# A change to a kernel

A Trainium2 kernel in raw Bass. Each change is traced through the code before it is run; then its result is given, and at the end why.

## The inputs

From the reference program:

~~~python
D_MODEL = 1024
BATCH = 1
SEQ = 256
DEPTH = 1
CHUNK = 64
N_MEM = 256
EPS = 1e-6
NEG_INF = -1e30
N_NORMS = 6
BRANCH_DIM = D_MODEL // 2
N_BRANCH = 3
HEAD_DIM = 64
A_Q_HEADS = BRANCH_DIM // HEAD_DIM
A_KV_HEADS = 2
A_GROUP = A_Q_HEADS // A_KV_HEADS
A_Q_DIM = A_Q_HEADS * HEAD_DIM
A_KV_DIM = A_KV_HEADS * HEAD_DIM
WINDOW = 128
WINDOW_CHUNKS = WINDOW // CHUNK
ATT_BLOCK = 128
SGU_CHUNK = 128
SGU_GROUPS = 4
SGU_DIM = BRANCH_DIM
SGU_GROUP_DIM = SGU_DIM // SGU_GROUPS
POOL_WINDOWS = (2, 4, 8, 16)
POOL_GROUPS = 4
POOL_DIM = BRANCH_DIM
POOL_GROUP_DIM = POOL_DIM // POOL_GROUPS
IN_SIZES = (A_Q_DIM, A_KV_DIM, A_KV_DIM, SGU_DIM, SGU_DIM, POOL_DIM, N_BRANCH * D_MODEL)
IN_DIM = A_Q_DIM + 2 * A_KV_DIM + 2 * SGU_DIM + POOL_DIM + N_BRANCH * D_MODEL
MEM_HEADS = 4
MEM_HEAD_DIM = 128
MEM_DIM = MEM_HEADS * MEM_HEAD_DIM
D_FF = 4 * D_MODEL
DEPTH_2 = 2
N_A = DEPTH_2 // 2
N_B = DEPTH_2 - N_A
N_HEADS = D_MODEL // HEAD_DIM
N_META = 16
BLOCK = 128
CONV_WIDTH = 3
def setup_inputs(seed=0):
    out = dict(first_inputs(seed))
    for name, value in second_inputs(seed + 1).items():
        if name != "x":
            out[name + "_2"] = value
    return out
def setup_inputs(seed=0):
    import zlib
    import numpy as np
    out = dict(_drawn_inputs(seed))
    spreads = {}
    factors = {'attn_sinks': 8.0,
     'norm_mix_g_2': 5.196,
     'norm_ffn_g_2': 4.959,
     'ffn_conv_b_2': 8.0,
     'rw_w1_2': 8.0,
     'rw_w2_2': 8.0,
     'rw_a0_2': 4.356,
     'rw_a1_2': 4.645,
     'rw_a2_2': 4.725,
     'rw_lnx_g_2': 64.0,
     'rw_lnx_b_2': 64.0,
     'kv_norm_g_2': 26.658,
     'final_norm_g_2': 8.082}
    for name, (base, spread) in spreads.items():
        noise = np.random.default_rng([zlib.crc32(name.encode()), seed]).standard_normal(out[name].shape)
        drawn = base * np.exp(spread * noise) if base else spread * noise
        out[name] = __import__('jax').numpy.asarray(drawn.astype(out[name].dtype))
    for name, factor in factors.items():
        out[name] = (out[name] * factor).astype(out[name].dtype)
    return out
~~~

## The kernel

This version passes the check below. Parts that the changes do not touch are left out, as marked.

~~~python
from contextlib import ExitStack
from dataclasses import dataclass
import numpy as np
import concourse.bass as bass
from concourse import mybir
ALU = mybir.AluOpType
ACT = mybir.ActivationFunctionType
F32 = mybir.dt.float32
AX_X = mybir.AxisListType.X
P = 128
D = 1024
KT = D // P
S = 256
META = 16
L = S + META
RING = 8
BLK = 8 * P
# ... lines 18 to 20 left out
GB = 4
N_QKV, N_SU, N_SV, N_PC, N_GATE = 6, 4, 4, 4, 24
N_IN = N_QKV + N_SU + N_SV + N_PC + N_GATE
FF = 4096 // P
F2 = 2816 // P
# ... lines 26 to 32 left out
FIRST = {}
_n = 0
for _name, _count in STREAM:
    FIRST[_name] = _n
# ... lines 37 to 46 left out
N_COLS = _n
CH = 64
# ... lines 49 to 81 left out
    at, n = {}, 0
    for k, v in parts.items():
        at[k] = (n, n + v.shape[1])
        n += v.shape[1]
    return np.concatenate([np.asarray(v, np.float32) for v in parts.values()], axis=1), at
CONSTS, CONST_AT = shape_constants()
# ... lines 88 to 106 left out
    def wait(self, eng, name, it=None):
# ... lines 108 to 111 left out
        self.sem, self.at, n = sem, {}, 0
# ... lines 113 to 115 left out
    def wait(self, eng, name, n=1):
        eng.wait_ge(self.sem, self.at[name] + n)
@dataclass
class Seven:
    first: int
    t: int
    groups: list
    banks: tuple
    place: dict
    i0: int
    n: int
    off: int
    own: bool
    pair0: int = 0
    group0: int = 0
    sums0: int = 0
    def block(self, i, g=0):
        return self.first + 2 * (len(self.groups) * i + g)
    def pair(self, i):
        return self.pair0 + i - self.i0
    def group(self, i, g):
        return self.group0 + len(self.groups) * (i - self.i0) + g
class Space:
    def __init__(self, tensor, width):
        self.t, self.width, self.at = tensor, width, 0
# ... lines 141 to 152 left out
def program(nc, stream, x_t, mem_t, meta_t, cols_d, consts_d, sinks_d, ws_t, b_sp, w_pool,
            w1_d, a1_d, g1_d, w2_d, a2_d, g2_d, out_t):
    with ExitStack() as ctx:
        def sem(name):
            return ctx.enter_context(nc.semaphore(name))
# ... lines 158 to 162 left out
        rs = ctx.enter_context(nc.sbuf_tensor("rs", [P, L], F32))
        width = (212863 // 4) - (RING * BLK + CONSTS.shape[1] + N_COLS + KT * L + 64 + L) - 16
        width -= width % 8
        arena = ctx.enter_context(nc.sbuf_tensor("arena", [P, width], F32))
        ps = ctx.enter_context(nc.psum_tensor("ps", [P, 8, 512], F32))
# ... lines 168 to 175 left out
        def over(a, n):
            return a.unsqueeze(1).to_broadcast([P, n, a.shape[1]])
# ... lines 178 to 220 left out
        XSUM = {"down": [arena[:, a:a + 2048].rearrange("p (k t) -> p k t", k=FF // 2)
                         for a in (sums_at, sums_at + 2048, free_at)]}
        WSUM = {"down": [arena[:, a:a + 2048].rearrange("p (n k m) -> p n k m", n=4, k=4)
                         for a in (free_at + 2048, keys_at)]}
        QUADS = {"down": [arena[:, 512 * i:512 * (i + 1)].rearrange("p (n t) -> p n t", n=4) for i in range(2)]}
        ld_c, ld_x, ld_m, ld_s = sem("ld_consts"), sem("ld_x"), sem("ld_mem"), sem("ld_small")
        landed = [sem(f"landed{i}") for i in range(RING)]
        used = sem("blocks_used")
# ... lines 229 to 232 left out
        ev = {}
        for name in ("qfirst", "qkvs", "gate", "branch", "out", "mem_k", "mem_v", "mem_q", "up", "down"):
            ev[name] = sem("ev_" + name)
        sqd, summed, rooted, normed = sem("squared"), sem("summed"), sem("rooted"), sem("normed")
# ... lines 237 to 241 left out
        mm_s, mm_m, mm_p, mm_n, mm_t, mm_tc, mm_o, mm_y = [sem("mem_" + s) for s in (
            "scores", "max", "exp", "norm", "turned", "turned_copied", "out", "done")]
# ... lines 244 to 250 left out
        halves, normed0, up_sq = sem("half_blocks_used"), sem("mem_normed"), sem("up_squared")
        merged_done = sem("merged_done")
        stored, passed = sem("stored"), sem("passed")
        NORM = {n: i + 1 for i, n in enumerate(
            ["mem", "in", "sgu", "out", "hm", "ym", "hf", "yf",
             "r1", "f1", "kv", "f2", "fin"])}
# ... lines 257 to 266 stand in the diff
            n_sums += sums
        def product_at(y, i, p, more=1):
            bank, at = y.place[p]
            return ps[:, y.banks[i % 2] + bank, at * y.t:(at + more) * y.t]
# ... lines 271 to 277 stand in the diff
            eng.wait_ge(landed[b % RING], v if it is None else it * 16 + v)
        two = Space(arena, width)
        ar = two.take(2, KT, L)
        bk = two.take(2, KT, L)
        kkn, r_y = ar[:, 0], ar[:, 1]
        bb, k2 = bk[:, 0], bk[:, 1]
        vv, gg = two.take(KT, L), two.take(KT, L)
        lw_at = two.at
        lw = two.take(KT, L)
        s16a, s16b = two.take(L), two.take(L)
        chunk_at = two.at
        hnp = two.take(KT, L + 1)
        assert two.at <= lora_at
        two.at = 4 * KT * L
        tw, ta, tg0, tg1 = two.take(L), two.take(L), two.take(L), two.take(L)
        two.at = lora_at
        w1s, a1s, g1s = two.take(KT, 64), two.take(KT, 64), two.take(KT, 160)
        w2s, a2s = two.take(D), two.take(D)
        g2s, g2t = two.take(D), two.take(D)
        assert two.at <= sq_at
        xx = two.take(KT, L)
        xm = [two.take(KT, L) for _ in range(3)]
        two.at = lora_at
        cum = two.take(KT, L)
        assert two.at <= lora_at + KT * (64 + 64 + 160)
        epre, ep = lw, xm[0]
        two.at = lora_at + KT * (64 + 64 + 160) + 4 * D + 4 * KT * L
        en = two.take(KT, L)
        dec = two.take(KT, NC)
        two.at = chunk_at
        gram = [two.take(KT, 2, 2 * CH) for _ in range(NC)]
        low = [two.take(KT, 2, CH) for _ in range(2)]
        uv = [two.take(KT, 2, CH) for _ in range(2)]
        akv = [two.take(KT, CH) for _ in range(2)]
        rhs_ = two.take(KT, CH)
        states = [two.take(KT, CH) for _ in range(2)]
        tmt = [two.take(KT, CH) for _ in range(NC)]
        two.at = lw_at
        tm = [two.take(KT, CH) for _ in range(2)]
        ysb = [two.take(KT, CH) for _ in range(2)]
        assert two.at <= lw_at + KT * L
        three = Space(arena, width)
        hf = three.take(KT, L)
        sqb = three.take(KT, L)
        cu = three.take(4, L)
        act2 = three.take(F2, L)
        hq = three.take(KT, L)
        kT, vT, qT, oT = [three.take(KT, L) for _ in range(4)]
        uu = three.take(4, L)
        at = KT * L * 3 + 4 * L + F2 * L
        XSUM["ffn"] = [arena[:, at + n * F2 // 2 * (L // 2):at + (n + 1) * F2 // 2 * (L // 2)].rearrange(
            "p (k t) -> p k t", k=F2 // 2) for n in range(3)]
        at += 3 * F2 // 2 * (L // 2)
        WSUM["ffn"] = [arena[:, at + 2048 * n:at + 2048 * (n + 1)].rearrange("p (n k m) -> p n k m", n=4, k=4)
                       for n in range(2)]
        assert at + 4096 <= KT * L * 7 + 4 * L + F2 * L
        act2_at = KT * L * 2 + 4 * L
        act2_4 = arena[:, act2_at:act2_at + F2 * L].rearrange("p (k b t) -> p k b t", k=F2 // 2, b=2)
        at = KT * L * 7 + 4 * L + F2 * L
        QUADS["ffn"] = [arena[:, at + 2 * L * n:at + 2 * L * (n + 1)].rearrange("p (n t) -> p n t", n=4)
                        for n in range(2)]
# ... lines 339 to 344 stand in the diff
        def x_summed_quarters(name):
            t = XSUM[name]
            return t if len(t) == 4 else (t[0], t[1], x_quarters(name)[1], t[2])
        four = Space(arena, width)
        ZW = L + (L - P) + META
# ... lines 350 to 352 left out
        assert four.at <= KT * L * 2 + 4 * L + F2 * L
        ZC = [0, L, L + L - P]
        for name in ("rw_r", "rw_k", "rw_v", "lora", "exp_kk", "exp_rk", "rw_o", "ffa_up", "ffa_down",
                     "sb_k", "sb_v", "sb_q", "sb_o", "ffb_up", "ffb_down"):
            ev[name] = sem("ev_" + name)
        ld_l = sem("ld_lora")
        mixed, mix_part, gated, centred_sq = sem("mixed"), sem("mixed_slices"), sem("gated"), sem("centred_squares")
# ... lines 360 to 384 left out
        res_sq, res_scaled, sq_added = sem("res_squared"), sem("res_scaled"), sem("squares_added")
        conv_done = sem("conv_summed")
        hq_scaled, final = sem("queries_scaled"), sem("final_slices")
        k_staged, k_z, k_vt, k_vk, k_abs, k_exp, k_ln, k_zr, k_l1, k_l, k_sfx, k_arg, k_w, k_o, k_od = [
# ... lines 389 to 392 left out
        def gps(n, w=L):
            return ps[:, n, 0:w]
        def second_sync(sp):
            for i in range(4):
                sp.wait_ge(final, i + 1)
                sp.dma_start(out_t[:, 2 * i:2 * i + 2, :], hf[:, 2 * i:2 * i + 2, META:L]).then_inc(stored, 16)
            sp.wait_ge(stored, 16 * 4)
        def second_tensor(pe, mm, tiles, total):
# ... lines 401 to 413 left out
            pe.wait_ge(rooted, 9)
# ... lines 415 to 458 left out
            tiles("rw_v", FIRST["rw_v"], 8, xm[2], L)
# ... lines 460 to 471 left out
            from_heads(s16a, "exp_kk", 16)
            pe.wait_ge(ev["exp_kk"], GB + 24)
            pe.sem_inc(ev["exp_rk"], GB)
            from_heads(s16b, "exp_rk")
            pe.sem_inc(ev["rw_o"], GB)
# ... lines 477 to 483 stand in the diff
                pe.wait_ge(res_sq, 8 * i + 8)
                mm(gps(bank), const("mean"), sqb[:, 7, :], False, True).then_inc(summed, 1)
# ... lines 486 to 493 stand in the diff
            ffn("ffa", 0, "rw_o")
# ... lines 495 to 519 stand in the diff
            x_of = {1: b11, 2: b21, 3: b22, 4: t4, 5: t1, 6: t2, 7: t3}
            lead, end = [{y.place[p][0]: p for p in order} for order in (ORDER[::-1], ORDER)]
# ... lines 522 to 527 stand in the diff
                    a11, a12, a21, a22 = w_quarters(b)
                    w_of = {1: a11, 2: a12, 3: s4, 4: a22, 5: s1, 6: s2, 7: s3}
                    arrived(pe, b)
                    arrived(pe, b + 1)
                    if i == y.i0:
                        pe.wait_ge(x_summed, y.sums0 + {"down": g + 1, "ffa_down": 2 * g + 2, "ffb_down": 2 * g + 2
                                                        }.get(name, SHARED.get(name, 1)))
                    for p in ORDER:
                        if p in (6, 7, 3):
                            pe.wait_ge(w_summed, done + {6: 2, 7: 3, 3: 4}[p])
                        bank = y.place[p][0]
                        for l in range(n):
                            last = mm(product_at(y, i, p), w_of[p][:, l, :], x_of[p][:, 4 * g + l, :],
                                      g == 0 and l == 0 and p == lead[bank],
                                      g == len(y.groups) - 1 and l == n - 1 and p == end[bank])
                        if g == len(y.groups) - 1 and p in (6, 4, 2):
                            last.then_inc(products, 1)
                    last.then_inc(used, 2)
        def keep_first_product(act, name, i):
            y = SEVEN[name]
            act.wait_ge(products, 3 * y.pair(i) + (1 if y.place is SPLIT else 3))
            if i >= 2:
                act.wait_ge(ev[name], y.off + 2 * (i - 1))
            nc.scalar.copy(QUADS[name][i % 2][:, 0, :], product_at(y, i, 1)).then_inc(p1_kept, 1)
        def weight_sums(dve, tt, name, i, g):
            y = SEVEN[name]
            b, done = y.block(i, g), 4 * y.group(i, g)
            a11, a12, a21, a22 = w_quarters(b)
            s1, s2, s3, s4 = [WSUM[name][y.group(i, g) % 2][:, x] for x in range(4)]
            arrived(dve, b)
            arrived(dve, b + 1)
            if b - 4 >= y.block(y.i0) or not y.own:
                dve.wait_ge(used, b - 2)
            tt(s1, a21, a22, ALU.add).then_inc(w_summed, 1)
            dve.wait_ge(w_summed, done + 1)
            tt(s2, s1, a11, ALU.subtract).then_inc(w_summed, 1)
            tt(s3, a11, a21, ALU.subtract).then_inc(w_summed, 1)
            dve.wait_ge(w_summed, done + 2)
            tt(s4, a12, s2, ALU.subtract).then_inc(w_summed, 1)
        def x_sums(link, tt, name, at=slice(None)):
            b11, b12, b21, b22 = [x[:, at, :] for x in x_quarters(name)]
            t1, t2, t3, t4 = [x[:, at, :] for x in x_summed_quarters(name)]
            link(tt(t1, b12, b11, ALU.subtract))
            link(tt(t2, b22, t1, ALU.subtract))
            tt(t3, b22, b12, ALU.subtract)
            tt(t4, b21, t2, ALU.subtract).then_inc(x_summed, 1)
        def seven_vector(dve, tt, name, quads, then=None):
            y = SEVEN[name]
            work = [(name, i, g) for i in range(y.i0, y.n) for g in range(len(y.groups))]
            if then:
                work.append((then, SEVEN[then].i0, 0))
            for at, (_, i, g) in enumerate(work):
                if at + 1 < len(work):
                    weight_sums(dve, tt, *work[at + 1])
                if g == 0 and at and at < len(work) - bool(then):
                    quads(i - 1)
            quads(y.n - 1)
        def chunk_tensor(pe, mm):
            pairs = [(q, p) for q in range(KT) for p in range(2)]
# ... lines 587 to 589 left out
            def grams(c):
                for hq in range(2):
                    if c == 0 and hq == 0:
                        pe.wait_ge(scan_fed, 1)
                    if c:
                        pe.wait_ge(gram_masked, 4 * (c - 1) + 2 * hq + 2)
# ... lines 596 to 683 left out
            def gain(c):
# ... lines 685 to 839 left out
        def load_lora(act):
            for dst, src in ((w1s, w1_d), (a1s, a1_d), (g1s, g1_d), (w2s[0:64, :], w2_d), (a2s[0:64, :], a2_d),
                             (g2s, g2_d[0:P, :]), (g2t[0:32, :], g2_d[P:160, :])):
                act.dma_start(dst, src).then_inc(ld_l, 16)
        def second_scalar(act, link, f, root, squares_of_res):
# ... lines 845 to 854 left out
            for j in range(24):
# ... lines 856 to 864 left out
                n, src = j % 8, gps(4 + j % GB)
                if j < 8:
                    ins = f(lw[:, n, :], src, ACT.Sigmoid, bias=col("w0", n))
                elif j < 16:
                    ins = f(bb[:, n, :], src, ACT.Sigmoid, bias=col("a0", n))
# ... lines 870 to 872 left out
            for j in range(8):
                act.wait_ge(used, FIRST["rw_v"] + j + 1)
                cp(vv[:, j, :], gps(j % GB)).then_inc(ev["rw_v"], 1)
            chunk_scalar(act)
            dve2.wait(act, "var")
            f(s16a[0:16, :], s16a[0:16, :], ACT.Sqrt).then_inc(y_root, 1)
            for n in range(KT):
# ... lines 880 to 903 stand in the diff
            def pair(m, it=None):
                for s in (2 * m, 2 * m + 1):
                    add = (lambda v: v) if it is None else (lambda v: it * 8 + v)
                    addp = (lambda v: v) if it is None else (lambda v: it * 4 + v)
                    act.wait_ge(ev[name + "_up"], add(GB + s + 1))
                    act.wait_ge(ffm, addp(m0 + m + 1))
                    if it is None:
                        sc, bi = cols[:, wc + s:wc + s + 1], cols[:, bc + s:bc + s + 1]
                    else:
                        sc, bi = cols[:, bass.ds(it * 8 + (wc + s), 1)], cols[:, bass.ds(it * 8 + (bc + s), 1)]
                    f(cu[:, s % 4, :], uu[:, s % 4, :], ACT.Identity, scale=sc, bias=bi).then_inc(ffc, 1)
                act.wait_ge(conv_done, add(layer * 2 * F2 + 2 * m + 1))
                f(cu[:, (2 * m) % 4, :], cu[:, (2 * m) % 4, :], ACT.Silu).then_inc(ffs, 1)
            with act.Fori(0, 5) as it:
                for m in range(4):
                    pair(m, it)
            for m in (20, 21):
                pair(m)
        def chunk_scalar(act):
            f, cp = nc.scalar.activation, nc.scalar.copy
            def turn(c):
# ... lines 925 to 938 left out
                for p in range(2):
                    s_ = HALF[1 - p]
                    cp(uv[c % 2][s_, :, p, :], ps[s_, 5, :].rearrange("p (q j) -> p q j", q=KT)).then_inc(v_copied, 1)
# ... lines 942 to 978 left out
        def second_vector(dve, link, v, tt, stt, ts, inverse_root, residual, normed_to, take):
# ... lines 980 to 1023 left out
            def heads_times(dst, src, name, mm0, op=ALU.mult, ext=None):
                for n in range(KT):
                    dve.wait_ge(head_mm, mm0 + n + 1)
                    tt(dst[:, n, :], src[:, n, :], gps(4 + n % GB), op).then_inc(ev[name], 1)
# ... lines 1028 to 1034 left out
            tt(bb, bb, en, ALU.mult)
# ... lines 1036 to 1054 left out
            heads_times(kkn, kkn, "exp_kk", 16)
            heads_times(r_y, vv, "exp_rk", 24)
            dve.wait_ge(lnx, 8)
            dve.wait_ge(ev["exp_rk"], GB + 8)
            for i in range(4):
                c = slice(2 * i, 2 * i + 2)
# ... lines 1061 to 1076 stand in the diff
                p1, u2, u3, u4 = [q[:, n, :] for n in range(4)]
                e, o = [[res[:, 2 * i + r, h * y.t:(h + 1) * y.t] for h in range(2)] for r in range(2)]
                pr = lambda p: product_at(y, i, p)
                def add_squares(j):
                    dve.wait_ge(res_sq, 8 * which + j)
                    return tt(sqb[:, 0, :], sqb[:, 0, :], sqb[:, j - 1, :], ALU.add)
                dve.wait_ge(p1_kept, y.pair(i) + 1)
                tt(u2, p1, pr(6), ALU.add)
                link(tt(o[0], o[0], p1, ALU.add))
                dve.wait_ge(products, 3 * y.pair(i) + 2)
                tt(u3, u2, pr(7), ALU.add)
                tt(o[1], o[1], u2, ALU.add)
                link(tt(e[0], e[0], pr(4), ALU.add))
                tt(e[0], e[0], u3, ALU.add)
                link(tt(e[1], e[1], u3, ALU.add))
                dve.wait_ge(products, 3 * y.pair(i) + 3)
                tt(e[1], e[1], pr(5), ALU.add).then_inc(ev[name], 1)
                link(tt(o[1], o[1], pr(5), ALU.add))
                tt(o[0], o[0], pr(2), ALU.add)
                if i:
                    link(add_squares(2 * i))
                dve.wait_ge(used, y.block(i + 1))
                tt(o[1], o[1], pr(3), ALU.add).then_inc(ev[name], 1)
                if i == 3:
                    add_squares(7).then_inc(sq_added, 1)
                elif i:
                    link(add_squares(2 * i + 1))
                if queries:
                    dve.wait_ge(ev[name], 2 * i + 2)
                    for j in (2 * i, 2 * i + 1):
# ... lines 1107 to 1128 stand in the diff
            inverse_root(13, L)
            dve.wait_ge(res_scaled, 8 * 4)
            for i in range(4):
                part = hf[:, 2 * i:2 * i + 2, META:L]
                tt(part, part, over(rs[:, META:L], 2), ALU.mult).then_inc(final, 1)
        def ffn_vector(dve, link, tt, stt, name, layer):
            b = FIRST[name + "_up"]
            wc = COLS["conv_w"] + layer * 3 * 2 * F2
            dve.sem_inc(ffm, 2)
            def pair(m, it=None):
                add = (lambda x: x) if it is None else (lambda x: it * 8 + x)
# ... lines 1140 to 1146 stand in the diff
                        at = wc + tap * 2 * F2 + s
                        w = cols[:, at:at + 1] if it is None else cols[:, bass.ds(it * 8 + at, 1)]
                        c = cu[:, s % 4, back:L]
                        ins = stt(out=c, in0=uu[:, s % 4, 0:L - back], scalar=w, in1=c, op0=ALU.mult,
                                  op1=ALU.add)
                        if back == 1:
                            link(ins)
                        else:
                            ins.then_inc(conv_done, 1)
                dve.wait_ge(conv_done, add(layer * 2 * F2 + 2 * m + 2))
                dve.wait_ge(ffs, addp(layer * F2 + m + 1))
                dst = act2[:, m, :] if it is None else act2[:, bass.ds(it * 4 + m, 1), :]
                tt(dst, cu[:, (2 * m) % 4, :], cu[:, (2 * m + 1) % 4, :], ALU.mult).then_inc(ffm, 1)
            with dve.Fori(0, 5) as it:
                link.enter(it, 10)
                for m in range(4):
                    pair(m, it)
                dve.wait_ge(ffm, it * 4 + (layer * (2 + F2) + 2 + 4))
                x_sums(link, tt, name + "_down", bass.ds(it * 2, 2))
                link.leave(5)
            weight_sums(dve, tt, name + "_down", 0, 0)
            for m in (20, 21):
                pair(m)
            dve.wait_ge(ffm, layer * (2 + F2) + 2 + F2)
            x_sums(link, tt, name + "_down", slice(10, 11))
        def chunk_vector(dve, link, v, tt, cpv):
# ... lines 1173 to 1175 left out
            def grams(c):
                for hq in range(2):
                    dve.wait_ge(gram_ready, 2 * c + hq + 1)
                    for p in range(2):
                        tt(gram[c][:, 4 * hq:4 * hq + 4, p, :],
                           ps[:, 4 + 2 * hq + p, :].rearrange("p (q j) -> p q j", q=4),
                           over(const("causal" if c else "causal0"), 4), ALU.mult).then_inc(gram_masked, 1)
# ... lines 1183 to 1193 left out
            def grow_y(c, m):
# ... lines 1195 to 1197 left out
                tt(ysb[c % 2], blocks(2 * (c % 2)), over(const(f"level{m}"), KT), ALU.mult).then_inc(y_masked[c % 2], 1)
# ... lines 1199 to 1212 left out
            def gain(c):
# ... lines 1214 to 1285 left out
        def stick_vector(dve, t, it, v, tt, stt, ts, cpv):
# ... lines 1287 to 1313 left out
            if t >= 2:
                u = t - 2
                unit(dve, k_o, u, it)
                dst = oT[:, u, :] if it is None else oT[:, bass.ds(it * 2 + u, 1), :]
                if it is not None:
                    take_wait(dve)
                cpv(dst, ps[:, 6, 0:L]).then_inc(k_od, 1)
        def second_gpsimd(pool, link, g):
            pool.wait_ge(zeroed, 1)
            pool.wait_ge(ev["sb_v"], GB + KT)
            for u in range(2):
                stage_keys(g, u, slice(u, u + 1))
            pool.wait_ge(ev["sb_q"], GB + KT)
# ... lines 1327 to 1334 left out
        def stage_queries(g, b, at):
            g.tensor_copy(qst[:, b:b + 1, :], qT[:, at, :]).then_inc(k_staged, 1)
# ... lines 1337 to 1342 left out
        block = ctx.enter_context(nc.Block())
        @block.sync
        def _(sp):
# ... lines 1346 to 1348 left out
            def in_order(b0, b1):
                turns = (b1 - b0) // RING
                with sp.Fori(0, turns) as i:
                    for b in range(b0, b0 + RING):
                        sp.wait_ge(used, i * RING + (b - RING + 1))
                        sp.dma_start(ring[:, b % RING, :], stream[bass.ds(i * RING + b, 1)].rearrange(
                            "o p c -> p (o c)")).then_inc(landed[b % RING], 16)
                for b in range(b0 + turns * RING, b1):
                    sp.wait_ge(used, b - RING + 1)
                    sp.dma_start(ring[:, b % RING, :], stream[b]).then_inc(landed[b % RING], 16)
            def in_pairs(name):
                y = SEVEN[name]
                per = len(y.groups)
                for i in range(4):
                    for g in range(per):
                        for r in range(2):
                            b = y.block(i, g) + r
                            sp.wait_ge(used, b - RING + 1)
# ... lines 1367 to 1376 left out
        def _(pe):
            def mm(out, lhs, rhs, start=True, stop=True):
                return nc.tensor.matmul(out, lhs, rhs, start=start, stop=stop)
            def tiles(name, b0, n, rhs, t, j0=0, norm=None, bank0=0, after=None):
                e = ev[name]
                def body(s, it=None):
                    b, j = b0 + s, j0 + s
                    arrived(pe, b, it)
                    pe.wait_ge(e, j + 1 if it is None else it * RING + (j + 1))
                    for k in range(KT):
                        if callable(norm) and s == 0:
                            norm(k)
                        elif norm and s == 0:
                            slice_done(norm_part, normed, norm, k)
                        last = mm(ps[:, bank0 + j % GB, 0:t], ring[:, b % RING, k * P:(k + 1) * P], rhs[:, k, :],
                                  k == 0, k == KT - 1)
                    last.then_inc(used, 1)
                turns = n // RING if n >= 2 * RING else 0
                head = n - turns * RING
                for s in range(head):
                    body(s)
                    if s == 0 and after:
                        after()
                if turns:
                    with pe.Fori(0, turns) as it:
                        for s in range(head, head + RING):
                            body(s, it)
            def slice_done(part, whole, which, k):
                if k in (0, 2, 4):
                    pe.wait_ge(part, 3 * which[0] + k // 2 + 1)
                elif k == 6:
                    pe.wait_ge(whole, which[1])
# ... lines 1409 to 1416 left out
            tiles("qfirst", FIRST["in"], 1, hu, S, bank0=4, norm=lambda k: pe.wait_ge(x_scaled, k // 2 + 1))
# ... lines 1418 to 1421 left out
            pe.wait_ge(rooted, 1)
# ... lines 1423 to 1428 left out
            pe.wait_ge(rooted, 2)
# ... lines 1430 to 1452 left out
            pe.wait_ge(rooted, 3)
# ... lines 1454 to 1496 left out
            for u in range(24):
# ... lines 1498 to 1506 left out
                last.then_inc(used if u % 2 else halves, 1)
# ... lines 1508 to 1520 left out
            pe.wait_ge(rooted, 4)
# ... lines 1522 to 1535 left out
            pe.wait_ge(rooted, 5)
# ... lines 1537 to 1542 left out
            for j in range(4):
# ... lines 1544 to 1549 left out
                last.then_inc(used, 1 if j < 3 else 5)
# ... lines 1551 to 1567 left out
            def mem_out(hh, j0, j1):
                for j in range(j0, j1):
# ... lines 1570 to 1576 left out
                    if hh and j % 2:
                        last.then_inc(used, 1)
# ... lines 1579 to 1585 left out
            def up_half(j, hh):
# ... lines 1587 to 1594 left out
                if hh:
                    last.then_inc(used, 1)
# ... lines 1597 to 1610 left out
            def total_hf():
                pe.wait_ge(rooted, 7)
# ... lines 1613 to 1615 left out
            pe.sem_inc(ev["up"], GB)
            tiles("up", FIRST["up"] + UH, FF - UH, h, S, j0=UH, after=total_hf)
            pe.wait_ge(ev["up"], GB + FF)
# ... lines 1619 to 1623 left out
        def _(act):
            link = Chain(act, act_chain)
            f = nc.scalar.activation
            def root(bank, t, scale=1.0, which=0):
                act.wait_ge(summed, which)
                f(rs[:, 0:t], ps[:, bank, 0:t], ACT.Sqrt, bias=eps_c, scale=scale).then_inc(rooted, 1)
# ... lines 1630 to 1638 left out
            for dst, src in ((sink_sb, sinks_d), (wst, ws_t), (wpl, w_pool), (bsp[0:1, :], b_sp),
                             (res[:, :, 0:META], meta_t)):
                act.dma_start(dst, src).then_inc(ld_s, 16)
            b = FIRST["in"]
            for j in range(4, 18):
# ... lines 1644 to 1646 left out
                act.wait_ge(used, b + j + 1)
# ... lines 1648 to 1657 left out
            for j in range(8):
                act.wait_ge(used, b + 18 + j + 1)
# ... lines 1660 to 1671 left out
            with act.Fori(0, 2) as it:
                for s in range(8):
                    act.wait_ge(used, it * 8 + (b + 26 + s + 1))
# ... lines 1675 to 1691 left out
            def squares_of_y(name, n, t, g, sc, sqv=None, ybuf=None, n0=0, seven=False):
                for j in range(n):
                    if seven and j % 2 == 0:
                        keep_first_product(act, name, j // 2)
                    act.wait_ge(ev[name], j + 1 if seven else GB + j + 1)
# ... lines 1697 to 1705 left out
            def squares_of_res(dst, src, done, n0, per=1):
                for i in range(4):
                    act.wait_ge(done, n0 + per * (i + 1))
                    f(dst[:, 2 * i:2 * i + 2, :], src[:, 2 * i:2 * i + 2, :], ACT.Square).then_inc(
# ... lines 1710 to 1712 left out
            def square(dst, src):
                f(dst, src, ACT.Square).then_inc(tail_act.sem, 1)
# ... lines 1715 to 1720 left out
            def keep_keys(j):
                act.wait_ge(used, b + j + 1)
# ... lines 1723 to 1751 left out
            def root_ym(hh):
                act.wait_ge(summed, 6 + hh)
                f(rs[:, HALVES[hh]], ps[:, 6 + hh, 0:P], ACT.Sqrt, bias=eps_c).then_inc(rooted, 1)
# ... lines 1755 to 1773 left out
            def relu(s, it=None, bank=None):
                add = (lambda n: n) if it is None else (lambda n: it * 8 + n)
                act.wait_ge(used, add(b + s + 1))
                act.wait_ge(up_sq, add(s + 1))
                f(tmp[:, s % 4, :], ps[:, s % GB if bank is None else bank, 0:S], ACT.Relu).then_inc(ev["up"], 1)
# ... lines 1779 to 1787 left out
        def _(dve):
# ... lines 1789 to 1791 left out
            def inverse_root(which, t):
                dve.wait_ge(rooted, which)
                link(v.reciprocal(rs[:, 0:t], rs[:, 0:t]))
            def residual(which, t, x, yv, up=None):
                dve.wait_ge(yg_done, up)
# ... lines 1797 to 1801 left out
                dve.wait_ge(res_up, 4 * up)
            def normed_to(dst, which, t, n):
                inverse_root(which, t)
                for i in range(4):
                    part = dst[:, 2 * i:2 * i + 2, :]
                    tt(part, part, over(rs[:, 0:t], 2), ALU.mult).then_inc(norm_part if i < 3 else normed, 1)
# ... lines 1808 to 1817 left out
            for i in range(4):
                c = slice(2 * i, 2 * i + 2)
                tt(h[:, c, :], hu[:, c, :], over(rs[:, 0:S], 2), ALU.mult).then_inc(norm_part if i < 3 else normed, 1)
            for j in range(4):
                dve.wait_ge(used, FIRST["in"] + j + 1)
                tt(qkv[:, j, :], ps[:, 4 + j, 0:S], rs[:, 0:S], ALU.mult).then_inc(ev["qfirst"], 1)
# ... lines 1824 to 1830 left out
            tt(memn, memn, over(rs[:, 0:S], KT), ALU.mult).then_inc(normed0, 1)
# ... lines 1832 to 1863 left out
            dve.wait_ge(rooted, 3)
            link(v.reciprocal(rs[:, 0:S], rs[:, 0:S]))
            tt(sv, sv, over(rs[:, 0:S], 4), ALU.mult).then_inc(arms_dve.sem, 1)
# ... lines 1867 to 1879 left out
            for u in range(24):
                n, br = u // 3, u % 3
                if u % 2:
                    dve.wait_ge(used, FIRST["branch"] + u // 2 + 1)
# ... lines 1884 to 1896 left out
            def take(name, b, n, dst, t, per=1):
                for j in range(n):
                    dve.wait_ge(used, b + per * (j + 1))
                    v.tensor_copy(dst[:, j, :], ps[:, j % GB, 0:t]).then_inc(ev[name], 1)
            for j in range(KT):
                dve.wait_ge(used, FIRST["out"] + j + 1)
# ... lines 1903 to 1921 left out
            for j in range(4):
                tail_pe.wait(dve, "queries", j + 1)
                tt(qm[:, j, :], ps[:, j, 0:S], rs[:, 0:S], ALU.mult).then_inc(ev["mem_q"], 1)
# ... lines 1925 to 1931 left out
            for c in range(2):
# ... lines 1933 to 1935 left out
                part = msc[:, 4 * c:4 * c + 4, :]
                tt(part, part, tot.unsqueeze(2).to_broadcast([P, 4, 2 * P]), ALU.mult).then_inc(mm_n, 1)
            dve.wait_ge(used, FIRST["mem_kv"] + 8)
# ... lines 1939 to 1945 left out
            def take_ym(hh, g):
                if hh:
                    dve.wait_ge(used, FIRST["mem_o"] + 2 * g + 2)
# ... lines 1949 to 1956 left out
            def residual_ym(hh):
                r = rs[:, HALVES[hh]]
                tail_act.wait(dve, ("ym_scaled0", "ym_scaled1")[hh])
                dve.wait_ge(rooted, 6 + hh)
# ... lines 1961 to 1977 left out
            def square(s, it=None):
                add = (lambda n: n) if it is None else (lambda n: it * 8 + n)
                dve.wait_ge(ev["up"], add(GB + s + 1))
                dst = act_up[:, s, :] if it is None else act_up[:, bass.ds(it * 8 + s, 1), :]
                tt(dst, tmp[:, s % 4, :], tmp[:, s % 4, :], ALU.mult).then_inc(up_sq, 1)
# ... lines 1983 to 2002 left out
            def quads_to_y(i):
                name, y = "down", SEVEN["down"]
                q = QUADS[name][i % 2]
                p1, u2, u3, u4 = [q[:, n, :] for n in range(4)]
                e, o = [[y1[:, 2 * i + r, h * P:(h + 1) * P] for h in range(2)] for r in range(2)]
                pr = lambda p: product_at(y, i, p)
                dve.wait_ge(p1_kept, y.pair(i) + 1)
                link(tt(u2, p1, pr(6), ALU.add))
                dve.wait_ge(products, 3 * y.pair(i) + 2)
                link(tt(u3, u2, pr(7), ALU.add))
                tt(e[0], u3, pr(4), ALU.add)
                dve.wait_ge(products, 3 * y.pair(i) + 3)
# ... lines 2015 to 2018 left out
                dve.wait_ge(used, y.block(i + 1))
# ... lines 2020 to 2068 left out
def kernel(**a):
# ... lines 2070 to 2080 left out
    pair = lambda w: w.reshape(w.shape[0], 2, P, 4 * P).transpose(0, 2, 1, 3).reshape(w.shape[0], P, BLK)
    both = lambda w: w.reshape(*w.shape[:-1], 2, F2, P).swapaxes(-3, -2).reshape(w.shape)
# ... lines 2083 to 2102 left out
    ins = {
        "stream": stream, "x_t": feature_tiles(a["x"][0]), "mem_t": feature_tiles(a["mem"][0]),
        "meta_t": feature_tiles(a["meta_tokens_2"]), "cols": np.ascontiguousarray(cols),
        "consts": CONSTS, "sinks": np.tile(a["attn_sinks"], (P, 1)),
        "ws_t": np.ascontiguousarray(a["w_spatial"][0].transpose(2, 0, 1)),
        "b_sp": a["b_spatial"][0].reshape(1, 512),
# ... lines 2109 to 2120 left out
~~~

## The check

Each version is built for the chip and then run in the instruction-level simulator with its race detector on. The run must end, and the outputs must be finite and agree with the reference within bounds. A version can fail by a data race, a semaphore race, a deadlock, NaN or inf, wrong values, a read of memory that it has not written, or a refusal by the build. The simulator fills memory that was never written with NaN and refuses most reads of bytes that still belong to an earlier tile.

## Change 1, to the kernel above

~~~diff
--- before.py
+++ after.py
@@ -257,10 +257,16 @@
         T2 = L // 2
         ORDER = (1, 6, 7, 4, 5, 2, 3)
         SPLIT = {1: (0, 0), 6: (0, 1), 7: (1, 0), 4: (1, 1), 5: (2, 0), 2: (2, 1), 3: (3, 0)}
+        WIDE = {7: (0, 0), 5: (0, 1), 4: (1, 0), 3: (1, 1), 1: (2, 0), 6: (2, 1), 2: (2, 2)}
         SEVEN, n_pairs, n_groups, n_sums = {}, 0, 0, 0
         for name, y, sums in (("down", Seven(FIRST["down"], P, [4] * 4, (4, 0), SPLIT, 0, 4, 0, True), 4),
-                              ("ffa_down", Seven(FIRST["ffa_down"], T2, [4, 4, 3], (0, 4), SPLIT, 0, 4, 0, True), 6),
-                              ("ffb_down", Seven(FIRST["ffb_down"], T2, [4, 4, 3], (0, 4), SPLIT, 0, 4, 0, True), 6)):
+                              ("rw_o", Seven(FIRST["rw_o"], T2, [4], (0, 4), SPLIT, 1, 4, GB, True), 1),
+                              ("ffa_down", Seven(FIRST["ffa_down"], T2, [4, 4, 3], (4, 0), SPLIT, 0, 4, 0, True), 6),
+                              ("sb_k", Seven(FIRST["sb_k"], T2, [4], (4, 0), WIDE, 1, 4, GB, True), 1),
+                              ("sb_v", Seven(FIRST["sb_v"], T2, [4], (4, 0), WIDE, 0, 4, GB, False), 0),
+                              ("sb_q", Seven(FIRST["sb_q"], T2, [4], (4, 0), WIDE, 0, 4, GB, False), 1),
+                              ("sb_o", Seven(FIRST["sb_o"], T2, [4], (0, 4), SPLIT, 1, 4, GB, True), 1),
+                              ("ffb_down", Seven(FIRST["ffb_down"], T2, [4, 4, 3], (4, 0), SPLIT, 0, 4, 0, True), 6)):
             y.pair0, y.group0, y.sums0 = n_pairs, n_groups, n_sums
             SEVEN[name] = y
             n_pairs, n_groups = n_pairs + y.n - y.i0, n_groups + len(y.groups) * (y.n - y.i0)
@@ -271,7 +277,7 @@
         def w_quarters(b):
             lower, upper = [ring[:, x % RING, :].rearrange("p (k c m) -> p k c m", k=4, c=2) for x in (b, b + 1)]
             return upper[:, :, 0, :], upper[:, :, 1, :], lower[:, :, 0, :], lower[:, :, 1, :]
-        SHARED = {}
+        SHARED = {"sb_v": 0}
         products, w_summed, p1_kept, x_summed = sem("products"), sem("weights_summed"), sem("p1_kept"), sem("x_summed")
         def arrived(eng, b, it=None):
             v = 16 * (b // RING + 1)
@@ -339,6 +345,19 @@
         SRC = {"down": act_up4, "ffa_down": act2_4, "ffb_down": act2_4}
         for names in (XSUM, WSUM, QUADS):
             names["ffa_down"] = names["ffb_down"] = names["ffn"]
+        at = three.at
+        square_w = [arena[:, at + 2048 * n:at + 2048 * (n + 1)].rearrange("p (n k m) -> p n k m", n=4, k=4)
+                    for n in range(2)]
+        at += 4096
+        square_x = [[arena[:, at + (4 * b + n) * 4 * T2:at + (4 * b + n + 1) * 4 * T2].rearrange("p (k t) -> p k t", k=4)
+                     for n in range(4)] for b in range(2)]
+        at += 32 * T2
+        square_q = [arena[:, at + 4 * T2 * n:at + 4 * T2 * (n + 1)].rearrange("p (n t) -> p n t", n=4)
+                    for n in range(2)]
+        assert at + 8 * T2 <= width
+        for n, (name, x) in enumerate((("rw_o", bb), ("sb_k", hf), ("sb_v", hf), ("sb_q", hq), ("sb_o", oT))):
+            SRC[name] = x.rearrange("p (k b) t -> p k b t", b=2)
+            XSUM[name], WSUM[name], QUADS[name] = square_x[name == "sb_q"], square_w, square_q
         def x_quarters(name):
             x, t = SRC[name], SEVEN[name].t
             return x[:, :, 0, 0:t], x[:, :, 0, t:2 * t], x[:, :, 1, 0:t], x[:, :, 1, t:2 * t]
@@ -477,7 +496,8 @@
             def gated_slice(k):
                 if k % 2 == 0:
                     pe.wait_ge(gated, k // 2 + 1)
-            tiles("rw_o", FIRST["rw_o"], 8, bb, L, norm=gated_slice)
+            tiles("rw_o", FIRST["rw_o"], 2, bb, L, norm=gated_slice)
+            seven_products(pe, mm, "rw_o")
             def total_of(i, bank):
                 pe.wait_ge(sq_added, i + 1)
                 mm(gps(bank), const("mean"), sqb[:, 0, :], True, False)
@@ -486,8 +506,9 @@
             def ffn(name, i, before):
                 up, down = name + "_up", name + "_down"
                 pe.sem_inc(ev[up], GB)
-                tiles(up, FIRST[up], 2 * F2, hf, L, bank0=4, norm=lambda k: pe.wait_ge(res_scaled, 8 * i + k + 1),
-                      after=lambda: total_of(i, 0))
+                pe.wait_ge(ev[before], GB + 6)
+                tiles(up, FIRST[up], 2 * F2, hf, L, norm=lambda k: pe.wait_ge(res_scaled, 8 * i + k + 1),
+                      after=lambda: total_of(i, 4))
                 pe.wait_ge(ev[before], GB + 8)
                 pe.wait_ge(rooted, 10 + i)
                 seven_products(pe, mm, down)
@@ -495,25 +516,25 @@
             pe.wait_ge(ev["ffa_up"], GB + 2 * F2)
             pe.sem_inc(ev["sb_k"], GB)
             pe.wait_ge(ev["ffa_down"], 6)
-            tiles("sb_k", FIRST["sb_k"], 8, hf, L, norm=lambda k: pe.wait_ge(res_scaled, 8 + k + 1),
-                  after=lambda: total_of(1, 4))
+            tiles("sb_k", FIRST["sb_k"], 2, hf, L, bank0=4, norm=lambda k: pe.wait_ge(res_scaled, 8 + k + 1),
+                  after=lambda: total_of(1, 7))
             pe.wait_ge(ev["ffa_down"], 8)
-            pe.wait_ge(rooted, 11)
+            seven_products(pe, mm, "sb_k")
+            pe.wait_ge(ev["sb_k"], GB + 6)
             pe.sem_inc(ev["sb_v"], GB)
-            tiles("sb_v", FIRST["sb_v"], 8, hf, L, bank0=4)
-            pe.wait_ge(ev["sb_k"], GB + 8)
-            pe.wait_ge(hq_scaled, 1)
+            seven_products(pe, mm, "sb_v", lambda: pe.wait_ge(ev["sb_k"], GB + 8))
+            pe.wait_ge(ev["sb_v"], GB + 6)
             pe.sem_inc(ev["sb_q"], GB)
-            tiles("sb_q", FIRST["sb_q"], 8, hq, L)
-            pe.wait_ge(ev["sb_v"], GB + 8)
+            seven_products(pe, mm, "sb_q", lambda: pe.wait_ge(ev["sb_v"], GB + 8))
             pe.wait_ge(ev["sb_q"], GB + 8)
             stick_units(pe, lambda t, it: stick_tensor(pe, mm, t, it))
             pe.wait_ge(k_od, KT)
             pe.sem_inc(ev["sb_o"], GB)
-            tiles("sb_o", FIRST["sb_o"], 8, oT, L)
+            tiles("sb_o", FIRST["sb_o"], 2, oT, L)
+            seven_products(pe, mm, "sb_o")
             ffn("ffb", 2, "sb_o")
             total_of(3, 4)
-        def seven_products(pe, mm, name, pairs=None):
+        def seven_products(pe, mm, name, second=None):
             y = SEVEN[name]
             b11, b12, b21, b22 = x_quarters(name)
             t1, t2, t3, t4 = x_summed_quarters(name)
@@ -522,6 +543,8 @@
             for i in range(y.i0, y.n):
                 if i >= 2:
                     pe.wait_ge(ev[name], y.off + 2 * (i - 1))
+                if second and i == y.i0 + 1:
+                    second()
                 for g, n in enumerate(y.groups):
                     b, done = y.block(i, g), 4 * y.group(i, g)
                     s1, s2, s3, s4 = [WSUM[name][y.group(i, g) % 2][:, x] for x in range(4)]
@@ -880,24 +903,27 @@
                 act.wait_ge(ev["exp_kk"], GB + 16 + n + 1)
                 ins = f(kkn[:, n, :], kkn[:, n, :], ACT.Identity, scale=col("lnx_g", n), bias=col("lnx_b", n))
                 ins.then_inc(lnx, 1)
-            residual_scalar(act, f, "rw_o", ("ffn_g", 0))
+            residual_scalar(act, f, "rw_o", ("ffn_g", 0), seven=1)
             ffn_scalar(act, f, root, "ffa", 0, 10)
-            residual_scalar(act, f, "ffa_down", ("kv_g", 0), seven=True)
-            root(4, L, which=11)
+            residual_scalar(act, f, "ffa_down", ("kv_g", 0), seven=0)
+            root(7, L, which=11)
+            for name in ("sb_k", "sb_v", "sb_q"):
+                for i in range(SEVEN[name].i0, 4):
+                    keep_first_product(act, name, i)
             stick_units(act, lambda t, it: stick_scalar(act, f, t, it))
-            residual_scalar(act, f, "sb_o", ("ffn_g", 8))
+            residual_scalar(act, f, "sb_o", ("ffn_g", 8), seven=1)
             ffn_scalar(act, f, root, "ffb", 1, 12)
-            residual_scalar(act, f, "ffb_down", ("fin_g", 0), seven=True)
+            residual_scalar(act, f, "ffb_down", ("fin_g", 0), seven=0)
             root(4, L, which=13)
-        def residual_scalar(act, f, name, gain, seven=False):
+        def residual_scalar(act, f, name, gain, seven):
             for j in range(KT):
-                if seven and j % 2 == 0:
+                if j % 2 == 0 and j >= 2 * seven:
                     keep_first_product(act, name, j // 2)
-                act.wait_ge(ev[name], j + 1 if seven else GB + j + 1)
+                act.wait_ge(ev[name], SEVEN[name].off + j + 1)
                 f(sqb[:, j, :], res[:, j, :], ACT.Square).then_inc(res_sq, 1)
                 f(hf[:, j, :], res[:, j, :], ACT.Copy, scale=col(gain[0], gain[1] + j)).then_inc(res_scaled, 1)
         def ffn_scalar(act, f, root, name, layer, which):
-            root(0, L, which=which)
+            root(4, L, which=which)
             wc = COLS["conv_w"] + layer * 3 * 2 * F2 + 2 * 2 * F2
             bc = COLS["conv_b"] + layer * 2 * F2
             m0 = layer * (2 + F2)
@@ -1061,16 +1087,9 @@
                 link(tt(kkn[:, c, :], kkn[:, c, :], r_y[:, c, :], ALU.add))
                 tt(bb[:, c, :], kkn[:, c, :], gg[:, c, :], ALU.mult).then_inc(gated, 1)
             def add_to_res(name, i):
-                for j in range(KT):
+                for j in range(2):
                     dve.wait_ge(used, FIRST[name] + j + 1)
                     tt(res[:, j, :], res[:, j, :], gps(j % GB), ALU.add).then_inc(ev[name], 1)
-                    if j >= 2:
-                        dve.wait_ge(res_sq, 8 * i + j)
-                        ins = tt(sqb[:, 0, :], sqb[:, 0, :], sqb[:, j - 1, :], ALU.add)
-                        if j < KT - 1:
-                            link(ins)
-                        else:
-                            ins.then_inc(sq_added, 1)
             def quads_to_res(name, i, which, queries=False):
                 y = SEVEN[name]
                 q = QUADS[name][i % 2]
@@ -1107,22 +1126,49 @@
                         last = ts(hq[:, j, :], res[:, j, :], col("mix_g", 8 + j), None, ALU.mult)
                     if i == 3:
                         last.then_inc(hq_scaled, 1)
-            def take_scaled(name, bank0, dst):
-                for j in range(KT):
-                    dve.wait_ge(used, FIRST[name] + j + 1)
-                    tt(dst[:, j, :], gps(bank0 + j % GB), rs[:, 0:L], ALU.mult).then_inc(ev[name], 1)
+            def quads_scaled(name, i, dst):
+                y = SEVEN[name]
+                q = QUADS[name][i % 2]
+                p1, u2, uv = q[:, 0, :], q[:, 1, :], q[:, 2:4, :]
+                quarters = dst[:, 2 * i:2 * i + 2, :].rearrange("p a (b t) -> p (a b) t", b=2)
+                two = lambda p: product_at(y, i, p, 2).rearrange("p (a t) -> p a t", a=2)
+                dve.wait_ge(used, y.block(i + 1))
+                dve.wait_ge(p1_kept, y.pair(i) + 1)
+                link(tt(u2, p1, product_at(y, i, 6), ALU.add))
+                tt(quarters[:, 2, :], p1, product_at(y, i, 2), ALU.add)
+                link(tt(uv, two(7), over(u2, 2), ALU.add))
+                tt(quarters[:, 0:4:3, :], uv, two(4), ALU.add)
+                link(tt(quarters[:, 1, :], uv[:, 0, :], product_at(y, i, 5), ALU.add))
+                part = dst[:, 2 * i:2 * i + 2, :]
+                tt(part, part, over(rs[:, 0:L], 2), ALU.mult).then_inc(ev[name], 2)
+            dve.wait_ge(gated, 4)
+            x_sums(link, tt, "rw_o")
+            weight_sums(dve, tt, "rw_o", 1, 0)
             add_to_res("rw_o", 0)
+            seven_vector(dve, tt, "rw_o", lambda i: quads_to_res("rw_o", i, 0))
             inverse_root(10, L)
             ffn_vector(dve, link, tt, stt, "ffa", 0)
             seven_vector(dve, tt, "ffa_down", lambda i: quads_to_res("ffa_down", i, 1, queries=True))
+            weight_sums(dve, tt, "sb_k", 1, 0)
+            dve.wait_ge(res_scaled, 8 * 2)
+            x_sums(link, tt, "sb_k")
             inverse_root(11, L)
-            take_scaled("sb_k", 0, kT)
-            take_scaled("sb_v", 4, vT)
+            for j in range(2):
+                dve.wait_ge(used, FIRST["sb_k"] + j + 1)
+                tt(kT[:, j, :], gps(4 + j), rs[:, 0:L], ALU.mult).then_inc(ev["sb_k"], 1)
+            seven_vector(dve, tt, "sb_k", lambda i: quads_scaled("sb_k", i, kT), then="sb_v")
+            dve.wait_ge(hq_scaled, 1)
+            x_sums(link, tt, "sb_q")
+            seven_vector(dve, tt, "sb_v", lambda i: quads_scaled("sb_v", i, vT), then="sb_q")
             v.memset(kst[:, :, L:384], 0.0)
             v.memset(vs2[:, :, L:384], 0.0).then_inc(zeroed, 1)
-            take_scaled("sb_q", 0, qT)
+            seven_vector(dve, tt, "sb_q", lambda i: quads_scaled("sb_q", i, qT))
             stick_units(dve, lambda t, it: stick_vector(dve, t, it, v, tt, stt, ts, cpv))
+            dve.wait_ge(k_od, KT)
+            x_sums(link, tt, "sb_o")
+            weight_sums(dve, tt, "sb_o", 1, 0)
             add_to_res("sb_o", 2)
+            seven_vector(dve, tt, "sb_o", lambda i: quads_to_res("sb_o", i, 2))
             inverse_root(12, L)
             ffn_vector(dve, link, tt, stt, "ffb", 1)
             seven_vector(dve, tt, "ffb_down", lambda i: quads_to_res("ffb_down", i, 3))
@@ -1140,7 +1186,7 @@
                 addp = (lambda x: x) if it is None else (lambda x: it * 4 + x)
                 for s in (2 * m, 2 * m + 1):
                     dve.wait_ge(used, add(b + s + 1))
-                    tt(uu[:, s % 4, :], gps(4 + s % GB), rs[:, 0:L], ALU.mult).then_inc(ev[name + "_up"], 1)
+                    tt(uu[:, s % 4, :], gps(s % GB), rs[:, 0:L], ALU.mult).then_inc(ev[name + "_up"], 1)
                 for s in (2 * m, 2 * m + 1):
                     dve.wait_ge(ffc, add(layer * 2 * F2 + s + 1))
                     for back, tap in ((1, 1), (2, 0)):
~~~

### Trace

1. Hunks in order.
 - `WIDE` and five new `SEVEN` entries are added; ffa/ffb banks become (4, 0). `SHARED` gets `sb_v: 0`.
 - `square_w`, `square_x`, `square_q` are placed from `three.at`.
 - PE: rw_o, sb_k and sb_o become two tiles plus three pairs; sb_v and sb_q become four pairs. `ffn` tiles move to banks 0-3 and its total to bank 4. sb_k's total moves to bank 7, and the PE waits on `rooted` 11 and `hq_scaled` go.
 - ACT: new `keep_first_product` calls; roots on banks 4 and 7.
 - DVE: `add_to_res` is cut to two tiles, `quads_scaled` is new, and x/weight sums are added. `uu` reads `gps(s % GB)`.

2. Space. `three.at` = 2·2176 + 1088 + 5984 + 5·2176 + 1088 = 23392 words. The new areas end at 23392 + 4096 + 4352 + 1088 = 32928. Layout `two` already needs at least lora_at (≥17960) + 2304 + 4096 + 8704 + 2176, over 35000, so the new assert holds.

3. Who else owns 23392..32928? Among others, the chunk buffers do (`gram`, `low`, `uv`, `akv`, `rhs_`, `states`, `tmt`). DVE first writes there after `dve.wait_ge(gated, 4)`, behind `exp_rk` and `lnx`, which follow the normalised chunk outputs. Some chunk lines are left out; the printed chain orders them. `hf` (0..2176) and `sqb` (to 4352) miss `bb` (4352..6528). `cu` overlaps `bb`, but is written only after up tiles that PE issues behind rw_o.

4. Are the weights laid out for quarters? `w_quarters` views a block as (k=4, c=2, m), so c is the contraction tile's parity. A natural 8-tile block fits, with b the even output tile and b+1 the odd one. The source `(k b)` split agrees. No host change is needed.

5. `WIDE` arithmetic. `lead` is {0:7, 1:4, 2:1} and `end` {0:5, 1:3, 2:2}. Bank 2 ends at column 3·136 = 408, below 512. `two(7)` is [p7, p5] and `two(4)` is [p4, p3]. With u2 = p1+p6, uv = [u2+p7, u2+p5]; quarter 0 = uv0+p4, quarter 3 = uv1+p3, quarter 1 = uv0+p5, quarter 2 = p1+p2. `quads_to_res` gives the same four sums. Each DVE instruction has at most one PSUM tensor input, as the Trainium skill's PSUM page requires.

6. Can ACT's copy of product 1 collide with PE? `WIDE` bank 2 holds 1, 6, 2, and ACT waits for `3 * pair + 3`, the increment on product 2. Product 3 then writes bank 1. `SPLIT` waits +1, after product 6 closes bank 0. DVE waits `p1_kept` first. The bank rule is kept.

7. Counts. pair0: rw_o 4, ffa 7, sb_k 11, sb_v 14, sb_q 18, sb_o 22, ffb 25. ACT keeps 3, 4, 3, 4, 4, 3, 4 in that order. group0: 16, 19, 31, 34, 38, 42, 45. DVE calls `weight_sums` as 16 then 17, 18; 19..30; 31 then 32, 33, 34 (`then`); 35..38; 39..41; 42 then 43, 44. All agree. x_summed: rw_o needs 5, ffa at most 11, sb_k 12, sb_v 12 + 0, sb_q 13, sb_o 14, and DVE produces exactly those.

8. Are slots of `square_w` overwritten early? sb_k i=3: b-4 = first+2, so it waits `used` first+4, pair 1 done. sb_k i=2 uses slot 0, last used by rw_o group 18, long finished. sb_v i=0 is not `own`: it waits b-2, which is sb_k first+6 if the stream keeps these names adjacent, so group 32 is done. The STREAM lines are left out; increments are in block order. sb_o begins after sb_q is wholly taken.

9. PSUM banks on PE.
 - rw_o: tiles 0, 1; pair 1 in 4-7, whose `exp_rk` reads precede `gated`; pair 2 in 0-3 after GB+2; pair 3 in 4-7 after GB+4.
 - Up tiles use 0-3 after GB+6, pair 2 taken. `total_of(i, 4)` writes bank 4 while pair 3 might be live. It waits `sq_added`, raised after pr(3) of pair 3 is read, which closes it.
 - ffa_down pair 0 in 4-7 waits `ev` GB+8 and `rooted`. Pair 1 in 0-3 follows x_summed 11, so every up bank has been read.
 - sb_k: `ev["ffa_down"]` 6 frees 4-7 for the tiles and bank 7; 8 frees 0-3. Pair 2 in 4-6 waits GB+2, both tiles taken.
 - sb_v: GB+6 frees 4-6, and `second` with GB+8 frees 0-2 before pair 1. sb_q is the same.

10. Does the removed `rooted` 11 wait expose bank 7? No product of sb_k, sb_v or sb_q touches bank 7. DVE passes `inverse_root(11)` before any sb_k take, and PE waits those takes before stick work. The removed `hq_scaled` wait: PE waits x_summed 13, which DVE raises after `dve.wait_ge(hq_scaled, 1)`. Both are replaced.

11. `QUADS` reuse. sb_v i=0 writes slot 0, last read by sb_k i=2; PE starts that pair only after GB+6. i=1 follows GB+8. i=2 waits GB+2 in `keep_first_product`. Reads are finished in each case.

12. Deadlock? sb_k: DVE at=1 waits `used` first+4, which PE reaches without a quads step, then quads(1) gives GB+4. At=2 waits pair 2, which needs only GB+2. Then quads(2) and quads(3). For sb_v, DVE at=0 waits for sb_k pair 3, already taken; at=3 waits for sb_v pair 2, needing GB+2 from quads(0). The ring holds eight blocks and the lookahead is at most two pairs. ACT's keeps run in PE's order. No cycle.

13. Squares for i0=1. i=1 adds sqb 1 and 2, i=2 adds 3 and 4, i=3 adds 5 and 6 with `sq_added`; PE adds 7. The waits 2..7 on `res_sq` are met by increments that precede them; sqb[0] is the base. This matches the removed loop.

14. DVE read-after-write in `quads_scaled`. The Trainium skill's Vector page names a semaphore as one cure for a stale same-engine read after write. u2, uv and the last quarter are linked. Quarters 2, 0 and 3 are older instructions in the strict FIFO, covered by the link on quarter 1 before `part` is read. kT lies over the ffn sums, whose PE reads ended with `used` at block(4).

15. Totals. Nothing found fails. The riskiest new access is `total_of(i, 4)` into bank 4 beside pair 3, closed by `pe.wait_ge(sq_added, i + 1)`. Next is the reuse of chunk memory, closed by `dve.wait_ge(lnx, 8)` and the waits before it. The forecast is a pass, with some doubt left for the omitted chunk and stick lines.

Verdict before the run: it passes the check (chance of passing: 86 in 100).

### Result

The version passed the check. It also gave the right result on a Trainium2 chip.

## Why change 1 passed

A near version failed with a data race:

~~~text
PsumBankConflict: PSUM bank conflict (core 0): PE WRITE(ps) and the earlier Activation READ(ps) both use PSUM bank 2, partitions 0-31, and nothing orders them: the earlier instruction is Activation instruction #423 and engine PE is only synchronized with Activation instructions through #422.
Prior Instruction I-7838 : ACT TensorCopy wait:S[ev_sb_k]>=8 out=[dt.float32@arena_set+32384:[[38504, 128], [1, 136]]] in=[dt.float32@ps_set+1024:[[4096, 128], [1, 136]]]  update:S[p1_kept]++1
[cut]
~~~

From that version to this one:

~~~diff
--- before.py
+++ after.py
@@ -523,8 +523,8 @@
             pe.wait_ge(ev["sb_k"], GB + 6)
             pe.sem_inc(ev["sb_v"], GB)
-            seven_products(pe, mm, "sb_v")
+            seven_products(pe, mm, "sb_v", lambda: pe.wait_ge(ev["sb_k"], GB + 8))
             pe.wait_ge(ev["sb_v"], GB + 6)
             pe.sem_inc(ev["sb_q"], GB)
-            seven_products(pe, mm, "sb_q")
+            seven_products(pe, mm, "sb_q", lambda: pe.wait_ge(ev["sb_v"], GB + 8))
             pe.wait_ge(ev["sb_q"], GB + 8)
             stick_units(pe, lambda t, it: stick_tensor(pe, mm, t, it))
@@ -535,5 +535,5 @@
             ffn("ffb", 2, "sb_o")
             total_of(3, 4)
-        def seven_products(pe, mm, name, pairs=None):
+        def seven_products(pe, mm, name, second=None):
             y = SEVEN[name]
             b11, b12, b21, b22 = x_quarters(name)
@@ -544,4 +544,6 @@
                 if i >= 2:
                     pe.wait_ge(ev[name], y.off + 2 * (i - 1))
+                if second and i == y.i0 + 1:
+                    second()
                 for g, n in enumerate(y.groups):
                     b, done = y.block(i, g), 4 * y.group(i, g)
~~~

The tightest place is the hand-over between `seven_products` calls. `sb_k`, `sb_v` and `sb_q` all use banks `(4, 0)` with `WIDE`, so pairs 1 and 3 sit in banks 0-2 and product 1 in bank 2. Before `sb_v`, PE waits only for `GB + 6`, which frees pair 2's banks 4-6.

In the near version nothing more stood before `sb_v` pair 1. The `i >= 2` wait does not apply, and product 1 needs no `w_summed` wait of its own. The message's read decodes as `sb_k` pair 3: the wait for 8 is GB + 4, input 1024 is bank 2, and output 32384 is slot 1 of `square_q` (31840 + 544). PE knew of ACT only through #422, likely pair 2's copy. The PE write is likely `sb_v` pair 1's product 1.

Now `second()` waits for `ev["sb_k"]` at `GB + 8`. DVE raises that at the end of `quads_scaled` for pair 3, after its `p1_kept` wait and its own bank reads. `sb_q` has the same wait on `sb_v`. The deciding rule, that two engines' accesses to one PSUM bank and quadrant must be ordered, is in the message and the Trainium skill's PSUM page.

The trace in hindsight. The forecast was right. Step 9 decided it: "`second` with GB+8 frees 0-2 before pair 1", and "sb_q is the same". Step 6 settles product 2 against ACT's copy inside a pair, and step 11 covers the `QUADS` slots over the same hand-over. Step 15 ranked `total_of(i, 4)` as the riskiest access, while the near version broke at the hand-over of step 9. Step 3 rested on left-out chunk lines, and step 8 on the unprinted STREAM order. The passing run settles both doubts for this version in the simulator, and the right result on the chip agrees.

To carry over. When consecutive products with alternating bank sets replace one another, check the second pair of each new call: a wait that frees the previous call's second-to-last pair does not free its last one, whose banks another engine may still be reading.
